# A change to a kernel

A Trainium2 kernel in Tile. Each change is traced through the code before it is run; then its result is given, and at the end why.

## The inputs

From the reference program:

~~~python
D_MODEL = 2048
BATCH = 1
SEQ = 256
DEPTH = 1
MIX_WIDTH = D_MODEL
HEAD_DIM = 128
DSWA_HEADS = (MIX_WIDTH // 2) // HEAD_DIM
DSWA_CONFIGS = ((128, 1), (512, 4), (2048, 16))
ROT_DIM = HEAD_DIM // 4
ROPE_THETA = 500000.0
MLA_HEADS = (MIX_WIDTH // 2) // HEAD_DIM
Q_LORA_RANK = 512
KV_LORA_RANK = 512
QK_NOPE_DIM = 128
QK_ROPE_DIM = 64
V_HEAD_DIM = 128
D_FF = 4 * D_MODEL
Q_BLOCK = 128
NORM_EPS = 1e-6
NEG_INF = -1e30
A_WIDTH = DSWA_HEADS * HEAD_DIM
IN_SPLITS = (A_WIDTH, 2 * A_WIDTH, 3 * A_WIDTH,
             3 * A_WIDTH + Q_LORA_RANK,
             3 * A_WIDTH + Q_LORA_RANK + KV_LORA_RANK)
IN_COLS = 3 * A_WIDTH + Q_LORA_RANK + KV_LORA_RANK + QK_ROPE_DIM
OUT_ROWS = DSWA_HEADS * HEAD_DIM + MLA_HEADS * V_HEAD_DIM
MIX_WIDTH_2 = D_MODEL
ATTN_WIDTH = MIX_WIDTH_2 // 2
ATTN_HEADS = ATTN_WIDTH // HEAD_DIM
KV_HEADS = 2
GQA_GROUP = ATTN_HEADS // KV_HEADS
WINDOW = 128
ATTN_BLOCK = 128
ROPE_THETA_2 = 10000.0
GLA_HEADS = 4
GLA_DECAY_RANK = 16
def setup_inputs(seed=0):
    out = dict(first_inputs(seed))
    for name, value in second_inputs(seed + 1).items():
        if name != "x":
            out[name + "_2"] = value
    return out
def setup_inputs(seed=0):
    import zlib
    import numpy as np
    out = dict(_drawn_inputs(seed))
    spreads = {}
    factors = {'norm1_g_2': 4.58,
     'attn_q_norm_g_2': 8.0,
     'attn_k_norm_g_2': 8.0,
     'attn_sink_2': 8.0,
     'gla_ba_fwd_2': 5.989,
     'gla_ba_bwd_2': 6.583,
     'gla_out_norm_g_2': 8.0,
     'norm2_g_2': 5.801,
     'conv_b_2': 6.298}
    for name, (base, spread) in spreads.items():
        noise = np.random.default_rng([zlib.crc32(name.encode()), seed]).standard_normal(out[name].shape)
        drawn = base * np.exp(spread * noise) if base else spread * noise
        out[name] = __import__('jax').numpy.asarray(drawn.astype(out[name].dtype))
    for name, factor in factors.items():
        out[name] = (out[name] * factor).astype(out[name].dtype)
    return out
~~~

## The kernel

This version passes the check below. Parts that the changes do not touch are left out, as marked.

~~~python
import math
from contextlib import ExitStack
import numpy as np
import concourse.bass as bass
import concourse.tile as tile
from concourse import mybir
from concourse._compat import with_exitstack
F32 = mybir.dt.float32
F32R = mybir.dt.float32r
BF16 = mybir.dt.bfloat16
I32 = mybir.dt.int32
AF = mybir.ActivationFunctionType
ALU = mybir.AluOpType
AX = mybir.AxisListType
PSUM = bass.MemoryType.PSUM
P = 128
T = 256
D = 2048
NC = 16
EPS = 1e-6
NEG = -1e30
G_PRE1, G_CQ, G_CKV, G_PRE2, G_PRE3, G_PRE4, G_BAF, G_BAB, G_CW, G_CB = (
    0, 16, 20, 24, 40, 56, 72, 76, 80, 80 + 264)
G_N = 80 + 352
A_DM, A_DC, A_CM, A_PERM, A_IROW, A_ICOL = 0, 384, 768, 1152, 1280, 1312
A_N = 1313
B_WM, B_COS, B_SIN = 0, 512, 768
B_N = 1024
def _constants():
    i = np.arange(P)[:, None]
    j = np.arange(P)[None, :]
    def causal(f):
        return np.concatenate([f(i, j), f(i + P, j), f(i + P, j + P)], axis=1)
    def count(t, s):
        d = t - s
        c = (d >= 0) & (d <= 128)
        c = c.astype(np.float32) + ((d >= 0) & (d % 4 == 0)) + ((d >= 0) & (d % 16 == 0))
        return c.astype(np.float32)
    cnt = causal(count)
    dmask = np.where(cnt > 0, 0.0, NEG)
    cmask = np.where(causal(lambda t, s: t >= s), 0.0, NEG)
    perm = np.zeros((P, P))
    for b in range(4):
        for r in range(32):
            if b % 2 == 0:
                perm[(b + 1) * 32 + r, b * 32 + r] = -1.0
            else:
                perm[(b - 1) * 32 + r, b * 32 + r] = 1.0
    theta = float(np.float32(500000.0))
    inv16 = theta ** (-np.arange(0, 32, 2) / 32.0)
    inv32 = theta ** (-np.arange(0, 64, 2) / 64.0)
    irow = np.tile(np.concatenate([inv16, inv16])[None, :], (P, 1))
    icol = inv32[np.arange(P) % 32][:, None]
    ca = np.concatenate([dmask, cnt, cmask, perm, irow, icol], axis=1).astype(np.float32)
    wm = []
    for tb in range(2):
        rel = np.arange(T)[None, :] - (tb * P + i)
        wm.append(np.where(np.abs(rel) <= 128, 0.0, NEG))
    inv = (1.0 / (10000.0 ** (np.arange(64) / 64.0)).astype(np.float32)).astype(np.float32)
    cos, sin = [], []
    for tb in range(2):
        ang = (np.arange(P) + tb * P).astype(np.float32)[:, None] * inv[None, :]
        ang = ang.astype(np.float32).astype(np.float64)
        cos += [np.cos(ang), np.cos(ang)]
        sin += [-np.sin(ang), np.sin(ang)]
    cb = np.concatenate(wm + cos + sin, axis=1).astype(np.float32)
    same = (i // 64) == (j // 64)
    mf = (same & (i <= j)).astype(np.int32)
    mb = (same & (i > j)).astype(np.int32)
    cm = np.concatenate([mf, mb], axis=1).astype(np.int32)
    return np.eye(P, dtype=np.float32), ca, cb, cm
WIDTH, RATE1, RATE2 = 2, 2, 2
@with_exitstack
def tile_two_blocks(ctx: ExitStack, tc: tile.TileContext, a: dict, out: bass.AP):
    nc = tc.nc
    wraw = ctx.enter_context(tc.tile_pool(name="wraw", bufs=3))
    whl = ctx.enter_context(tc.tile_pool(name="whl", bufs=6))
    big = ctx.enter_context(tc.tile_pool(name="big", bufs=12))
    cst = ctx.enter_context(tc.tile_pool(name="cst", bufs=1))
    scr = ctx.enter_context(tc.tile_pool(name="scr", bufs=2))
    sml = ctx.enter_context(tc.tile_pool(name="sml", bufs=4))
    psb = ctx.enter_context(tc.tile_pool(name="psb", bufs=5, space=PSUM))
    drm = ctx.enter_context(tc.tile_pool(name="drm", bufs=1, space=bass.MemoryType.DRAM))
    pss = ctx.enter_context(tc.tile_pool(name="pss", bufs=3, space=PSUM))
    def slot(shape, dt, name):
        return big.tile(shape, dt, tag="s8", name=name)
    def scratch(shape, name, dt=F32):
        return scr.tile(shape, dt, tag="t2", name=name, bufs=10)
    def junk():
        return scr.tile([P, 512], BF16, tag="junk", name="junk", bufs=2)
    def col(n, name):
        return sml.tile([P, n], F32, tag="col", name=name, bufs=24)
    def bankb(name):
        return psb.tile([P, 512], F32, tag="b", name=name)
    def banks(name):
        return pss.tile([P, 512], F32, tag="s", name=name)
    def mm(ps, lhsT, rhs, start, stop):
        nc.tensor.matmul(ps, lhsT, rhs, start=start, stop=stop, skip_group_check=True)
    def flip(ps, src, start):
        nc.tensor.matmul(ps, src, ident, start=start, stop=True, is_transpose=True, skip_group_check=True)
    def bcast_rows(src, n):
        return bass.AP(tensor=src.tensor, offset=src.offset, ap=[[0, P], [1, n]])
    ident = cst.tile([P, P], F32, tag="ident", name="ident")
    gains = cst.tile([P, G_N], F32, tag="gains", name="gains")
    mhalf = cst.tile([P, 4], F32, tag="mhalf", name="mhalf")
    hpi = cst.tile([P, 1], F32, tag="hpi", name="hpi")
    one = cst.tile([P, 1], F32, tag="one", name="one")
    nc.sync.dma_start(gains[:, :G_PRE2], a["gains"][:, :G_PRE2])
    nc.vector.memset(mhalf, -0.5)
    nc.vector.memset(one, 1.0)
    nc.vector.memset(hpi, math.pi / 2)
    nc.scalar.activation(junk()[:, :1], one, AF.Square)
    class Side:
        def __init__(self):
            self.todo, self.rate = [], 0
        def add(self, key, gen):
            self.todo.append((key, gen))
        def step(self):
            for i in range(min(WIDTH, len(self.todo))):
                try:
                    next(self.todo[i][1])
                except StopIteration:
                    del self.todo[i]
                    return
        def tick(self):
            for _ in range(self.rate):
                if self.todo:
                    self.step()
        def flush(self, keys=None):
            while any(keys is None or k in keys for k, _ in self.todo):
                self.step()
    side = Side()
    def split(hi, lo, src):
        nc.scalar.copy(hi, src)
        return nc.vector.tensor_sub(lo, src, hi.bitcast(F32))
    def rstd(ss, n, width):
        v = col(n, "v")
        nc.vector.tensor_scalar(v, ss, 1.0 / width, EPS, op0=ALU.mult, op1=ALU.add)
        r = col(n, "r")
        nc.gpsimd.tensor_tensor(r, v, mhalf[:, :n], op=ALU.pow)
        return r
    def token_sum(ps, parts, start, stop):
        n = len(parts)
        for tb in range(2):
            for i, q in enumerate(parts):
                mm(ps[:, tb:tb + 1], q[:, tb * P:(tb + 1) * P], one, start and tb == 0 and i == 0,
                   stop and i == n - 1)
    def new_T(n, name):
        tiles = [slot([P, 4, 2, T], F32R, f"{name}{j}") for j in range((n + 3) // 4)]
        return tiles
    def hl(tiles, c):
        t = tiles[c // 4]
        return t[:, c % 4, 0, :], t[:, c % 4, 1, :]
    def hl2(tiles, c):
        return tiles[c // 4][:, c % 4].rearrange("p a t -> p (a t)")
    def spread(r):
        ps = banks("spr")
        for tb in range(2):
            mm(ps[:, tb * P:(tb + 1) * P], r[:, tb:tb + 1].to_broadcast([P, P]), ident, tb == 0, True)
        return ps[:, :T]
    def gain(g):
        return gains[:, g:g + 1]
    def scaled_split(hi, lo, src, g):
        nc.scalar.activation(hi, src, AF.Copy, scale=g)
        return nc.vector.scalar_tensor_tensor(lo, src, g, hi.bitcast(F32), op0=ALU.mult, op1=ALU.subtract)
    def w_parts(nk, n, loads, pieces=1, first=False, fold=None):
        raw = wraw.tile([P, nk, n], F32, tag="raw", name="raw")
        q = nk // pieces
        for i in range(pieces):
            if first:
                fetch_xT(i, 1)
            for o, m, src in loads:
                nc.sync.dma_start(raw[:, i * q:(i + 1) * q, o:o + m],
                                  src[i * q * P:(i + 1) * q * P].rearrange("(k p) n -> p k n", p=P))
        h = nk // max(2, pieces)
        for i in range(nk // h):
            if first:
                split_xT(i)
            hi = whl.tile([P, h, n], F32R, tag="hi", name="whi")
            lo = whl.tile([P, h, n], F32R, tag="lo", name="wlo")
            r = raw[:, i * h:(i + 1) * h]
            if fold is None:
                split(hi, lo, r)
            else:
                for k in range(h):
                    scaled_split(hi[:, k], lo[:, k], r[:, k], gain(fold + i * h + k))
            yield [(i * h + k, hi[:, k], lo[:, k]) for k in range(h)]
            side.tick()
    def stream(xT, ks, loads_of, ktile=4, before=None, pieces=1, both=False, fold=None):
        nk = len(ks)
        for k0 in range(0, nk, ktile):
            kk = min(ktile, nk - k0)
            if before is not None:
                before(k0)
            for part in w_parts(kk, *loads_of(ks[k0], kk),
                                pieces=pieces if k0 == 0 else 2 if pieces > 1 and k0 == ktile else 1,
                                first=pieces > 1 and k0 == 0, fold=None if fold is None else fold + k0):
                yield [(k0 + k == 0, k0 + k == nk - 1, *hl(xT, ks[k0 + k]),
                        *([hl2(xT, ks[k0 + k])] if both else []), wh, wl) for k, wh, wl in part]
    def rows_mm(ps, tb, part, n=512):
        s = slice(tb * P, (tb + 1) * P)
        o = ps[tb][:, :n]
        for first, last, xh, xl, wh, wl in part:
            mm(o, xh[:, s], wh, first, False)
            mm(o, xh[:, s], wl, False, False)
            mm(o, xl[:, s], wh, False, last)
    def proj_b(xT, ks, loads_of, evac, n=512, before=None, fold=None):
        ps = [bankb(f"pb{tb}") for tb in range(2)]
        for part in stream(xT, ks, loads_of, before=before, fold=fold):
            for e in part:
                for tb in range(2):
                    rows_mm(ps, tb, [e], n)
        for tb in range(2):
            evac(tb, ps[tb])
    TRAIL = LEAD = 8
    def proj_last(xT, ks, loads_of, evac, done0=None, mid=None, before=None):
        ps = [bankb(f"pb{tb}") for tb in range(2)]
        held, k = [], 0
        for part in stream(xT, ks, loads_of, before=before):
            if k < len(ks) - TRAIL:
                for e in part:
                    for tb in range(2):
                        rows_mm(ps, tb, [e])
            else:
                rows_mm(ps, 0, part)
                held.append(part)
            k += len(part)
        evac(0, ps[0])
        if done0:
            done0()
        for i, part in enumerate(held):
            if i == len(held) - 1 and mid:
                mid()
            rows_mm(ps, 1, part)
        evac(1, ps[1])
    def proj_first(xT, ks, loads_of, flips, evac, n=512, fold=None):
        ps = [bankb(f"pb{tb}") for tb in range(2)]
        parts = stream(xT, ks, loads_of, fold=fold)
        got = [next(parts), next(parts)]
        flips(0, 1)
        rows_mm(ps, 0, got[0], n)
        got.append(next(parts))
        flips(0, 2)
        rows_mm(ps, 0, got[1], n)
        got.append(next(parts))
        flips(0, 3)
        rows_mm(ps, 0, got[2], n)
        flips(1, 0)
        rows_mm(ps, 0, got[3], n)
        flips(1, 1)
        rows_mm(ps, 1, got[0], n)
        rows_mm(ps, 1, got[1], n)
        flips(1, 2)
        rows_mm(ps, 1, got[2], n)
        flips(1, 3)
        rows_mm(ps, 1, got[3], n)
        for part in parts:
            for e in part:
                for tb in range(2):
                    rows_mm(ps, tb, [e], n)
        for tb in range(2):
            evac(tb, ps[tb])
    def flipper(hT, src_of, g0=None):
        def flips(tb, j):
            ps = banks("fl")
            src = src_of(tb, j)
            for i in range(4):
                flip(ps[:, i * P:(i + 1) * P], src[:, i * P:(i + 1) * P], i == 0)
            hi = hT[j][:, :, 0, tb * P:(tb + 1) * P]
            lo = hT[j][:, :, 1, tb * P:(tb + 1) * P]
            pv = ps.rearrange("p (c t) -> p c t", t=P)
            if g0 is None:
                split(hi, lo, pv)
            else:
                for i in range(4):
                    scaled_split(hi[:, i], lo[:, i], pv[:, i], gain(g0 + 4 * j + i))
        return flips
    def col4(j):
        return slice(j * 512, (j + 1) * 512)
    def mean_of(ss, n, pre, extra=None):
        t = col(1, "mt")
        nc.vector.reduce_sum(t, ss[:, :n], axis=AX.X)
        if extra is None:
            nc.vector.tensor_scalar(pre, t, 1.0 / D, EPS, op0=ALU.mult, op1=ALU.add)
        else:
            nc.vector.scalar_tensor_tensor(pre, t, 1.0 / D, extra, op0=ALU.mult, op1=ALU.add)
    def last_rstd(ss, pre):
        v = col(1, "lv")
        nc.vector.scalar_tensor_tensor(v, ss, 1.0 / D, pre, op0=ALU.mult, op1=ALU.add)
        r = col(1, "lr")
        nc.gpsimd.tensor_tensor(r, v, mhalf[:, :1], op=ALU.pow)
        return r
    def sum_squares(src, res):
        ss = col(2, "ssq")
        for tb in range(2):
            s4 = col(4, "ss4")
            for j in range(4):
                nc.scalar.activation(junk(), src[tb][:, col4(j)], AF.Square, accum_out=s4[:, j:j + 1])
                yield
            nc.vector.reduce_sum(ss[:, tb:tb + 1], s4, axis=AX.X)
            yield
        res.append(rstd(ss, 2, D))
    def proj_a(xT, ks, loads_of, evac, n=512, ktile=4, before=None, pieces=1):
        ps = [bankb(f"pa{b}") for b in range(n // 256)]
        def body(part):
            for m in range(n // P):
                o = ps[m // 2][:, (m % 2) * T:(m % 2) * T + T]
                c = slice(m * P, (m + 1) * P)
                for first, last, xh, xl, wh, wl in part:
                    mm(o, wh[:, c], xh, first and m % 2 == 0, False)
                    mm(o, wh[:, c], xl, False, False)
                    mm(o, wl[:, c], xh, False, last)
        for part in stream(xT, ks, loads_of, ktile, before, pieces):
            body(part)
        evac(ps)
    turn = [0]
    def proj_m(xT, ks, loads_of, evac, fold=None):
        turn[0] ^= 1
        ps = [banks(f"pm{b}") if turn[0] and b < 3 else bankb(f"pm{b}") for b in range(4)]
        for part in stream(xT, ks, loads_of, both=True, fold=fold):
            for m in range(4):
                c = slice(m * P, (m + 1) * P)
                for first, last, xh, xl, xb, wh, wl in part:
                    mm(ps[m], wh[:, c], xb, first, last)
                    mm(ps[m][:, T:], wl[:, c], xh, False, last)
        for m in range(4):
            evac(m, ps[m][:, :T], ps[m][:, T:])
    def cols_of(w, c0, n=512):
        return lambda k, kk: (n, [(0, n, w[k * P:(k + kk) * P, c0:c0 + n])])
    def evac_hl(dst, c, ps):
        hi, lo = hl(dst, c)
        nc.scalar.copy(hi, ps)
        nc.vector.tensor_sub(lo, ps, hi.bitcast(F32))
    hT = new_T(NC, "hT")
    xT = [slot([P, 8, T], F32, f"xT{j}") for j in range(2)]
    def chunk(tiles, c, n=1):
        t = tiles[c // 8]
        return t[:, c % 8] if n == 1 else t[:, c % 8:c % 8 + n]
    def fetch_xT(k, n):
        nc.sync.dma_start(chunk(xT, k, n), a["xt"][k * P:(k + n) * P, :].rearrange("(k p) t -> p k t", p=P)
                          if n > 1 else a["xt"][k * P:(k + 1) * P, :])
    def split_xT(k):
        scaled_split(*hl(hT, k), chunk(xT, k), gain(G_PRE1 + k))
    def load_xT(k0):
        if k0 == 0:
            return
        for k in range(k0, k0 + 4, 2):
            fetch_xT(k, 2)
        for k in range(k0, k0 + 4):
            split_xT(k)
    def square_stats(src, width, res):
        sq = [slot([P, 8, T], F32, f"sq{j}") for j in range(2)]
        for j in range(2):
# ... lines 354 to 367 left out
        ps = banks("st")
        token_sum(ps, [sq[0][:, 0]], True, True)
        res.append(rstd(ps[:, 0:2], 2, width))
    r1 = []
    ca = cst.tile([P, A_N], F32, tag="cc", name="ca")
    trig = cst.tile([P, 2, T + 32], F32, tag="rot", name="trig")
    sin_t, cos_t = trig[:, 0, :], trig[:, 1, :]
    def load_tables():
# ... lines 376 to 388 left out
        def parts_of(value, bits):
            res = []
            for b in bits:
                if b:
                    e = math.floor(math.log2(value)) - b + 1
                    p = math.floor(value / 2.0 ** e) * 2.0 ** e
                else:
                    p = float(np.float32(value))
                res.append(p)
                value -= p
            return res
        def reduce_by(period, bits):
            kk = scratch([P, T + 32], "kk")
            magic = 12582912.0
            nc.vector.tensor_scalar(kk, ang, 1.0 / period, magic, op0=ALU.mult, op1=ALU.add)
            yield
            nc.vector.tensor_scalar(kk, kk, magic, None, op0=ALU.subtract)
            yield
            for p in parts_of(period, bits):
                nc.vector.scalar_tensor_tensor(ang, kk, -p, ang, op0=ALU.mult, op1=ALU.add)
                yield
        yield from reduce_by(2 * math.pi * 4096, (7, 7, 7, 7, 0))
        yield from reduce_by(2 * math.pi, (8, 12, 0))
        nc.vector.tensor_scalar(ang, ang, math.pi, -math.pi, op0=ALU.min, op1=ALU.max)
        nc.scalar.activation(sin_t, ang, AF.Sin)
        nc.scalar.activation(ang, ang, AF.Abs)
        nc.scalar.activation(cos_t, ang, AF.Sin, bias=hpi, scale=-1.0)
    w_in = a["w_in"]
    def before_first(k0):
        load_xT(k0)
        if k0 == 12:
            nc.sync.dma_start(ident, a["ident"])
            nc.sync.dma_start(ca, a["ca"])
            side.add("r1", square_stats(xT, D, r1))
            side.add("tables", load_tables())
    def latent(c0, g0, name, **kw):
        dst = new_T(4, name)
        rs = []
        def evac(ps):
            sq = [scratch([P, 2, T], "lsq") for _ in range(2)]
            for c in range(4):
                src = ps[c // 2][:, (c % 2) * T:(c % 2) * T + T]
                scaled_split(*hl(dst, c), src, gain(g0 + c))
                nc.scalar.activation(sq[c // 2][:, c % 2], src, AF.Square)
            nc.vector.tensor_add(sq[0], sq[0], sq[1])
            nc.vector.tensor_add(sq[0][:, 0], sq[0][:, 0], sq[0][:, 1])
            rs.append(sq[0])
        def total():
            pst = banks("lst")
            token_sum(pst, [rs[0][:, 0]], True, True)
            ss = col(2, "lss")
            nc.vector.tensor_copy(ss, pst[:, 0:2])
            return ss
        proj_a(hT, range(NC), cols_of(w_in, c0), evac, **kw)
        return dst, total
    def latent_rstd(ss):
        t = col(2, "lt")
        nc.vector.scalar_tensor_tensor(t, r1[0], 1.0 / 512, r1[0], op0=ALU.mult, op1=ALU.mult)
        nc.vector.tensor_mul(t, t, ss)
        r = rstd(t, 2, 1.0)
        nc.vector.tensor_mul(r, r, r1[0])
        return r
    side.rate = 1
    cqT, sum_q = latent(3072, G_CQ, "cqT", before=before_first, pieces=4)
    ckT, sum_kv = latent(3584, G_CKV, "ckT")
# ... lines 454 to 457 left out
    def rope_T(src, dst):
        ps = banks("rp")
        mm(ps[:, :T], perm, src, True, True)
        t = scratch([P, T], "rpt")
        nc.vector.tensor_mul(t, ps[:, :T], sin_t[:, :T])
        nc.vector.tensor_mul(dst, src, cos_t[:, :T])
        nc.vector.tensor_add(dst, dst, t)
# ... lines 465 to 468 left out
    raw = wraw.tile([P, NC, 64], F32, tag="raw", name="raw")
    nc.sync.dma_start(raw, w_in[:, 4096:4160].rearrange("(k p) n -> p k n", p=P))
    ps = bankb("kr")
    for i in range(2):
        hi = whl.tile([P, 8, P], F32R, tag="hi", name="whi")
        lo = whl.tile([P, 8, P], F32R, tag="lo", name="wlo")
        for j in range(2):
            split(hi[:, :, j * 64:(j + 1) * 64], lo[:, :, j * 64:(j + 1) * 64], raw[:, i * 8:(i + 1) * 8])
        for k in range(8):
            xh, xl = hl(hT, i * 8 + k)
            mm(ps[:, :T], hi[:, k], xh, i == 0 and k == 0, False)
            mm(ps[:, :T], hi[:, k], xl, False, False)
            mm(ps[:, :T], lo[:, k], xh, False, i == 1 and k == 7)
    nc.scalar.copy(krT, ps[:, :T])
    def key_rope():
        r1row = scratch([P, T], "r1row")
        nc.scalar.copy(r1row, spread(r1[0]))
        nc.vector.tensor_mul(krT, krT, r1row)
        rope_T(krT, krR)
        for j in range(2):
            nc.vector.memset(krz[j], 0.0)
            nc.vector.tensor_copy(krz[j][j * 64:(j + 1) * 64], krR[j * 64:(j + 1) * 64])
# ... lines 491 to 493 left out
    for pr in range(4):
        raw = wraw.tile([P, 4, 2, 192], F32, tag="raw", name="raw")
# ... lines 496 to 498 left out
        for i in range(2):
            hi = whl.tile([P, 2, 384], F32R, tag="hi", name="whi")
            lo = whl.tile([P, 2, 384], F32R, tag="lo", name="wlo")
            r = raw[:, 2 * i:2 * i + 2]
            for o, m, q in ((0, 128, slice(0, 128)), (256, 64, slice(128, 192))):
                split(hi[:, :, o:o + 2 * m].rearrange("p k (h n) -> p k h n", h=2),
                      lo[:, :, o:o + 2 * m].rearrange("p k (h n) -> p k h n", h=2), r[:, :, :, q])
            for k in range(2):
                xh, xl = hl(cqT, 2 * i + k)
                for m in range(3):
                    o = ps[m // 2][:, (m % 2) * T:(m % 2) * T + T]
                    c = slice(m * P, (m + 1) * P)
                    mm(o, hi[:, k, c], xh, i == 0 and k == 0 and m % 2 == 0, False)
                    mm(o, hi[:, k, c], xl, False, False)
                    mm(o, lo[:, k, c], xh, False, i == 1 and k == 1)
            side.tick()
        if pr == 0:
            rq = latent_rstd(ssq)
# ... lines 517 to 524 left out
    def mix_for(chunk):
        j = chunk // 4
        if j not in mixes:
            mixes[j] = new_T(4, f"mix{j}_")
        return mixes[j]
    def attend(qT, kT, extra, v_of, scale, mask, cnt, chunk):
        ps = banks("sc")
        for i, (o, q0, nk) in enumerate(((0, 0, P), (P, P, T))):
            mm(ps[:, o:o + nk], qT[:, q0:q0 + P], kT[:, :nk], i == 0, extra is None)
            if extra is not None:
                mm(ps[:, o:o + nk], extra[0][:, q0:q0 + P], extra[1][:, :nk], False, True)
        s = scratch([P, 384], "s")
        if extra is None:
            nc.vector.scalar_tensor_tensor(s, ps[:, :384], scale, mask, op0=ALU.mult, op1=ALU.add)
        else:
            for i, r in enumerate((slice(0, P), slice(P, 384))):
                nc.vector.scalar_tensor_tensor(s[:, r], ps[:, r], scale[:, i:i + 1], mask[:, r],
# ... lines 542 to 547 left out
        for i, r in enumerate(rng):
            nc.vector.reduce_max(nm[:, i:i + 1], s[:, r], axis=AX.X, negate=True)
        yield
        e = scratch([P, 384], "e")
        for i, r in enumerate(rng):
            if cnt is None:
                nc.scalar.activation(e[:, r], s[:, r], AF.Exp, bias=nm[:, i:i + 1], accum_out=sm[:, i:i + 1])
            else:
                nc.scalar.activation(e[:, r], s[:, r], AF.Exp, bias=nm[:, i:i + 1])
                nc.vector.scalar_tensor_tensor(e[:, r], e[:, r], 1.0, cnt[:, r], op0=ALU.mult, op1=ALU.mult,
# ... lines 558 to 571 left out
        po = banks("po")
        mm(po[:, :T], v_of(0), pT[:, :T], True, False)
        mm(po[:, P:T], v_of(1), pT[:, T:384], False, True)
        yield
        evac_hl(mix_for(chunk), chunk % 4, po[:, :T])
    def mla(h):
        return attend(qn[:, h, :], kn[:, h, :], (qrT[h // 2], krz[h % 2]),
                      lambda tb: vb[:, tb, h * P:(h + 1) * P], rq,
                      ca[:, A_CM:A_CM + 384], None, 8 + h)
    rkvrow = scratch([P, T], "rkvrow")
    nc.scalar.copy(rkvrow, spread(rkv))
    side.rate = RATE1
    for pr in range(4):
        pk, pv = bankb("pk"), bankb("pv")
# ... lines 586 to 610 left out
    def rope_heads(tb, ps, dst):
        nc.scalar.activation(dst, ps, AF.Copy, scale=r1[0][:, tb:tb + 1])
        xr = dst.rearrange("p (h d) -> p h d", d=P)[:, :, 0:32].rearrange("p h (a b) -> p h a b", b=16)
        s = slice(T + 16 * tb, T + 16 * tb + 16)
        cb_ = cos_t[:, s].unsqueeze(1).unsqueeze(1).to_broadcast([P, 4, 2, 16])
        sb_ = sin_t[:, s].unsqueeze(1).unsqueeze(1).to_broadcast([P, 4, 2, 16])
        t1 = scr.tile([P, 4, 2, 16], F32, tag="rt", name="rt1", bufs=4)
        t2 = scr.tile([P, 4, 2, 16], F32, tag="rt", name="rt2", bufs=4)
        nc.vector.tensor_mul(t1, xr, cb_)
        nc.vector.tensor_mul(t2, xr, sb_)
        nc.vector.tensor_sub(xr[:, :, 0, :], t1[:, :, 0, :], t2[:, :, 1, :])
        nc.vector.tensor_add(xr[:, :, 1, :], t1[:, :, 1, :], t2[:, :, 0, :])
    def heads_T(nat, nh, dst_of):
        for h0 in range(0, nh, 2):
            ps = banks("hT")
            for h in range(2):
                for tb in range(2):
                    flip(ps[:, h * T + tb * P:h * T + (tb + 1) * P],
                         nat[tb][:, (h0 + h) * P:(h0 + h + 1) * P], h == 0 and tb == 0)
            nc.scalar.copy(dst_of(h0), ps.rearrange("p (h t) -> p h t", t=T))
    for nm in ("q", "k"):
        qkT[nm] = slot([P, 8, T], F32, f"a_{nm}T")
    def proj_qk(nm, c0, blk):
        nat = {}
        def evac(tb, ps):
            nat[tb] = scratch([P, 512], "nat")
            rope_heads(tb, ps, nat[tb])
        proj_b(hT, range(NC), cols_of(w_in, c0 + blk * 512), evac)
        heads_T(nat, 4, lambda h0: qkT[nm][:, blk * 4 + h0:blk * 4 + h0 + 2, :])
# ... lines 640 to 643 left out
    def dswa(h):
        return attend(qkT["q"][:, h, :], qkT["k"][:, h, :], None,
                      lambda tb: va[:, tb, h * P:(h + 1) * P], P ** -0.5,
                      ca[:, A_DM:A_DM + 384], ca[:, A_DC:A_DC + 384], h)
# ... lines 648 to 659 left out
    MK = [8, 9, 10, 11, 12, 13, 14, 15, 0, 1, 2, 3, 4, 5, 6, 7]
    mix = [None] * 4
    def need(k0):
        side.flush(MK[k0:k0 + 4])
        for j in mixes:
            mix[j] = mixes[j][0]
    def bank3(ps):
        return ps.rearrange("p (m t) -> p m t", t=T)
    class Post:
        def __init__(self, xN, yg, ss, pre):
            self.xN, self.yg, self.ss, self.pre = xN, yg, ss, pre
        def chain(self, tb):
            r = last_rstd(self.ss[tb][:, 3:4], self.pre[tb])
            for j in range(4):
                x = self.xN[tb][:, col4(j)]
                nc.vector.scalar_tensor_tensor(x, self.yg[tb][:, col4(j)], r, x, op0=ALU.mult, op1=ALU.add)
        def src(self, tb, j):
            return self.xN[tb][:, col4(j)]
    def sums():
        return [col(4, f"ss{tb}") for tb in range(2)], [col(1, f"pre{tb}") for tb in range(2)]
# ... lines 680 to 683 left out
    for g in range(4):
        def evac(tb, ps):
            nc.scalar.activation(junk(), ps, AF.Square, accum_out=ss[tb][:, g:g + 1])
            nc.vector.tensor_mul(yg[tb][:, col4(g)], ps, gp[:, col4(g)])
            if g == 2:
                mean_of(ss[tb], 3, pre[tb])
        if g < 3:
            proj_b(mix, MK, cols_of(a["w_out"], g * 512), evac, before=need)
        else:
            proj_last(mix, MK, cols_of(a["w_out"], g * 512), evac, lambda: post.chain(0), lambda: flips(0, 0))
            post.chain(1)
    r2 = []
    acc = [slot([P, D], F32, f"acc{tb}") for tb in range(2)]
    SB = 16
    ss, pre = sums()
    for sb in range(64 // SB):
# ... lines 700 to 711 left out
        for g in range(SB // 4):
            def evac(m, main, cross):
                uf = scratch([P, T], "uf")
                t = scratch([P, T], "rl")
                nc.scalar.copy(t, cross)
                nc.vector.tensor_add(t, main, t)
                nc.vector.scalar_tensor_tensor(uf, t, 0.0, t, op0=ALU.max, op1=ALU.mult)
                split(*hl(u, 4 * g + m), uf)
            cols = cols_of(a["w_up"], (sb * SB + g * 4) * P)
            if sb == 0 and g == 0:
                uN = {}
                def evac_rows(tb, ps):
                    t = scratch([P, 512], "rl")
                    uN[tb] = scratch([P, 512], "un")
                    nc.scalar.activation(t, ps, AF.Relu)
                    nc.vector.scalar_tensor_tensor(uN[tb], ps, 0.0, t, op0=ALU.max, op1=ALU.mult)
                def flip_rows():
                    f = flipper(u, lambda tb, j: uN[tb])
                    for tb in range(2):
                        f(tb, 0)
                        yield
                proj_first(hT, range(NC), cols, flips, evac_rows, fold=G_PRE2)
                side.rate = 1
                side.add("r2", sum_squares(xN, r2))
                side.add("u", flip_rows())
            else:
                proj_m(hT, range(NC), cols, evac, fold=G_PRE2)
        if sb == 0:
# ... lines 740 to 744 left out
        for g in range(4):
            def evac(tb, ps):
                o = acc[tb][:, col4(g)]
                if sb == 0:
                    nc.scalar.copy(o, ps)
                    return
                nc.vector.tensor_add(o, ps, o)
                if end:
                    nc.scalar.activation(junk(), o, AF.Square, accum_out=ss[tb][:, g:g + 1])
                    nc.vector.tensor_mul(o, o, gp[:, col4(g)])
                    if g == 2:
                        mean_of(ss[tb], 3, pre[tb], e4[:, tb:tb + 1])
            cols = lambda k, kk: (512, [(0, 512, a["w_down"][(sb * SB + k) * P:(sb * SB + k + kk) * P, col4(g)])])
            if end and g == 3:
                proj_last(u, range(SB), cols, evac, lambda: post.chain(0), lambda: flips(0, 0))
                post.chain(1)
            else:
                proj_b(u, range(SB), cols, evac)
    r3 = []
    cb_t = cst.tile([P, B_N], F32, tag="cc", name="cb_t")
    nc.sync.dma_start(cb_t, a["cb"])
    cm_t = cst.tile([P, 2 * P], I32, tag="cm", name="cm_t")
    nc.sync.dma_start(cm_t, a["cm"])
    rows = cst.tile([P, 128 + 128 + 256 + 8], F32, tag="rows", name="rows")
# ... lines 769 to 777 left out
    def swapped(t):
        v = t.rearrange("p (a b) -> p a b", b=64)
        return v[:, ::-1, :]
    rts = cst.tile([P, 2, 2, 2, P], F32, tag="rot", name="rts")
# ... lines 782 to 791 left out
    x2 = drm.tile([T, D], F32, name="x2")
    vg0 = {}
    proj_first(hT, range(NC), cols_of(w_in2, 2560), flips, vg0.__setitem__)
    side.rate = 1
    side.add("r3", sum_squares(xN, r3))
    for tb in range(2):
# ... lines 798 to 835 left out
    def kg_evac(ps):
        for b in range(2):
            nc.vector.tensor_mul(qkg[:, 1, 2 * b:2 * b + 2, :], bank3(ps[b]),
                                 r3row.unsqueeze(1).to_broadcast([P, 2, T]))
    kv = slot([P, 8, T], F32, "kv2")
    kaT = kv[:, 0:2, :]
    vw = kv[:, 2:4, :]
    lrN = kv[:, 4, 0:64].rearrange("p (b n) -> p b n", b=2)
    lrT = kv[0:32, 5, :]
    kan = {tb: scratch([P, 512], "kan") for tb in range(2)}
    pst = [bankb("ka0"), bankb("ka1"), bankb("kb0"), bankb("kb1")]
    psq = [bankb("qg0"), banks("qg1")]
    side.rate = 1
    for k0 in range(0, NC, 4):
        rows_ = slice(k0 * P, (k0 + 4) * P)
        for n, loads in ((272, [(0, 272, w_in2[rows_, 1024:1296])]),
                         (272, [(0, 240, w_in2[rows_, 1296:1536]), (240, 32, w_in2[rows_, 4608:4640])]),
                         (512, [(0, 512, w_in2[rows_, 1536:2048])])):
            for part in w_parts(4, n, loads):
                part = [(k0 + k == 0, k0 + k == NC - 1, *hl(hT, k0 + k), wh, wl) for k, wh, wl in part]
                if n == 512:
                    for m in range(4):
                        o = psq[m // 2][:, (m % 2) * T:(m % 2) * T + T]
                        c = slice(m * P, (m + 1) * P)
                        for first, last, xh, xl, wh, wl in part:
                            mm(o, wh[:, c], xh, first and m % 2 == 0, False)
                            mm(o, wh[:, c], xl, False, False)
                            mm(o, wl[:, c], xh, False, last)
                    continue
                half = 0 if len(loads) == 1 else 1
                for first, last, xh, xl, wh, wl in part:
                    for tb in range(2):
                        o = pst[2 * half + tb][:, :272]
                        s = slice(tb * P, (tb + 1) * P)
                        mm(o, xh[:, s], wh, first, False)
                        mm(o, xh[:, s], wl, False, False)
                        mm(o, xl[:, s], wh, False, last)
    for b in range(2):
        nc.scalar.copy(qkg[:, 0, 2 * b:2 * b + 2, :], bank3(psq[b]))
    nc.vector.scalar_tensor_tensor(qkg[:, 0], qkg[:, 0], P ** -0.5, r3row.unsqueeze(1).to_broadcast([P, 4, T]),
                                   op0=ALU.mult, op1=ALU.mult)
    for tb in range(2):
        for dst, src in ((vw[:, tb, 0:16], pst[tb][:, 256:272]), (vw[:, tb, 16:256], pst[2 + tb][:, 0:240]),
                         (lrN[:, tb, :], pst[2 + tb][:, 240:272])):
            nc.scalar.activation(dst, src, AF.Copy, scale=r3[tb])
    def k_heads():
        for tb in range(2):
            yield from norm_rope("k", tb, pst[tb][:, :256], 2, kan[tb][:, :256])
            yield
        heads_T(kan, 2, lambda h0: kaT)
        ready.append("k")
    ready = []
    side.add("k", k_heads())
    ps = banks("lrT")
    for tb in range(2):
        mm(ps[:32, tb * P:(tb + 1) * P], lrN[:, tb, :], ident, tb == 0, True)
    nc.scalar.copy(lrT, ps[:32, :T])
    zz = slot([P, 4, 2, T], F32, "zz")
    az = slot([P, 4, 2, T], F32, "az")
    def decay():
        for h in range(4):
            ps = banks("z")
            for d in range(2):
                mm(ps[:, d * T:(d + 1) * T], wa2[:, d, h * P:(h + 1) * P], lrT, d == 0, True)
            for d, g0 in ((0, G_BAF), (1, G_BAB)):
                ba = gains[:, g0 + h:g0 + h + 1]
                nc.scalar.activation(az[:, h, d, :], ps[:, d * T:(d + 1) * T], AF.Abs, bias=ba)
                yield
                nc.vector.tensor_scalar(zz[:, h, d, :], ps[:, d * T:(d + 1) * T], ba, 0.0, op0=ALU.add, op1=ALU.min)
        azf = az.rearrange("p h d t -> p (h d t)")
        zzf = zz.rearrange("p h d t -> p (h d t)")
        yield
        pieces = [slice(i * 512, (i + 1) * 512) for i in range(4)]
        for s in pieces:
            ins = nc.scalar.activation(azf[:, s], azf[:, s], AF.Exp, scale=-1.0)
            yield
        for s in pieces:
            with tc.issue_after(ins.ins):
                nc.scalar.activation(azf[:, s], azf[:, s], AF.Ln, bias=one)
            yield
            nc.vector.tensor_sub(zzf[:, s], zzf[:, s], azf[:, s])
        ready.append("z")
    side.rate = RATE2
    side.add("z", decay())
    proj_a(hT, range(NC), cols_of(w_in2, 2048), kg_evac)
    sm64 = misc[:, 0]
    nc.vector.memset(sm64, 1.0)
    nc.vector.memset(sm64[:, 0, 0:T:64], 0.0)
    nc.vector.memset(sm64[:, 1, 63:T:64], 0.0)
    nc.vector.memset(sm64[:, 2, 0:T:128], 0.0)
    nc.vector.memset(sm64[:, 3, 127:T:128], 0.0)
    att = slot([P, 4, 512], F32, "att")
    IG = 1.0 / 16.0
    def gla(h):
        while "z" not in ready:
            yield
        tmp = [slot([P, 4, 2, T], F32, f"gt{j}") for j in range(2)]
        b6 = tmp[0][:, 0]
        b12 = tmp[0][:, 1]
        for i, b in enumerate((b6, b12)):
            yield
            nc.vector.tensor_tensor_scan(b[:, 0, :], sm64[:, 2 * i, :], zz[:, h, 0, :], 0.0,
                                         op0=ALU.mult, op1=ALU.add)
            nc.vector.tensor_tensor_scan(b[:, 1, ::-1], sm64[:, 2 * i + 1, ::-1], zz[:, h, 1, ::-1], 0.0,
                                         op0=ALU.mult, op1=ALU.add)
        yield
        ad = tmp[0][:, 2]
        for d, rf in ((0, 32), (1, 31)):
            bv = b6[:, d, :].rearrange("p (c i) -> p c i", i=64)
            nc.vector.tensor_sub(ad[:, d, :].rearrange("p (c i) -> p c i", i=64), bv,
                                 bv[:, :, rf:rf + 1].to_broadcast([P, 4, 64]))
        qd = ad
        kd = tmp[0][:, 3]
        yield
        nc.scalar.activation(kd, ad, AF.Exp, scale=-IG)
        nc.scalar.activation(qd, ad, AF.Exp, scale=IG)
        yield
        qv = qkg[:, 0, h, :].unsqueeze(1).to_broadcast([P, 2, T])
        kv_ = qkg[:, 1, h, :].unsqueeze(1).to_broadcast([P, 2, T])
        nc.vector.tensor_mul(qd, qd, qv)
        nc.vector.tensor_mul(kd, kd, kv_)
        yield
        qi = tmp[1][:, 0]
        ki = tmp[1][:, 1]
        for i, (b, n) in enumerate(((b6, 64), (b12, 128))):
            bv = b.rearrange("p d (c e i) -> p d c e i", e=2, i=n)
            qv_ = qi[:, i, :].rearrange("p (c e i) -> p c e i", e=2, i=n)
            kv2 = ki[:, i, :].rearrange("p (c e i) -> p c e i", e=2, i=n)
            c = T // (2 * n)
            yield
            nc.scalar.activation(qv_[:, :, 0, :], bv[:, 1, :, 0, :], AF.Exp, scale=IG)
            nc.scalar.activation(qv_[:, :, 1, :], bv[:, 0, :, 1, :], AF.Exp, scale=IG)
            nc.vector.tensor_sub(kv2[:, :, 0, :], bv[:, 0, :, 0, n - 1:n].to_broadcast([P, c, n]), bv[:, 0, :, 0, :])
            nc.vector.tensor_sub(kv2[:, :, 1, :], bv[:, 1, :, 1, 0:1].to_broadcast([P, c, n]), bv[:, 1, :, 1, :])
        yield
        nc.scalar.activation(ki, ki, AF.Exp, scale=IG)
        nc.vector.tensor_mul(qi, qi, qv)
        yield
        nc.vector.tensor_mul(ki, ki, kv_)
        pd, px = banks("pd"), banks("px")
        for d in range(2):
            for b in range(2):
                s = slice(b * P, (b + 1) * P)
                mm(pd[:, d * T + b * P:d * T + (b + 1) * P], kd[:, d, s], qd[:, d, s], d == 0 and b == 0, True)
        yield
        lo_, hi_ = slice(0, P), slice(P, T)
        mm(px[:, 0:128], ki[:, 0, lo_], qi[:, 0, lo_], True, True)
        mm(px[:, 128:256], ki[:, 1, lo_], qi[:, 1, hi_], False, True)
        mm(px[:, 256:384], ki[:, 1, hi_], qi[:, 1, lo_], False, True)
        mm(px[:, 384:512], ki[:, 0, hi_], qi[:, 0, hi_], False, True)
        yield
        nc.scalar.copy(att[:, h, :], px)
        at_h = att[:, h, :]
        yield
        for d in range(2):
            for b in range(2):
                yield
                o = at_h[:, b * 384:b * 384 + P]
                nc.vector.copy_predicated(o, cm_t[:, d * P:(d + 1) * P], pd[:, d * T + b * P:d * T + (b + 1) * P])
    for h in range(4):
# ... lines 996 to 998 left out
    def window(h):
# ... lines 1000 to 1003 left out
        for tb in range(2):
            mm(ps[:, tb * T:(tb + 1) * T], qaT[:, h, tb * P:(tb + 1) * P], kaT[:, g, :], tb == 0, True)
        s = scratch([P, 512], "ws")
        nc.vector.scalar_tensor_tensor(s, ps, P ** -0.5, cb_t[:, B_WM:B_WM + 512], op0=ALU.mult, op1=ALU.add)
# ... lines 1008 to 1043 left out
        def q_heads(blk, src):
            nat = {}
            for tb in range(2):
                nat[tb] = scratch([P, 512], "nat")
                yield from norm_rope("q", tb, src[tb], 4, nat[tb])
                yield
            heads_T(nat, 4, lambda h0: qaT[:, blk * 4 + h0:blk * 4 + h0 + 2, :])
            ready.append(f"q{blk}")
        src = {}
        proj_b(hT, range(NC), cols_of(w_in2, blk * 512), src.__setitem__)
        side.add(f"q{blk}", q_heads(blk, src))
        for h in range(4):
            side.add(4 * blk + h, window(4 * blk + h))
    sg = slot([P, 2, 1024], F32, "sg")
    for blk in range(2):
        def evac(tb, ps):
            o = sg[:, tb, blk * 512:(blk + 1) * 512]
            nc.scalar.activation(o, ps, AF.Silu, scale=r3[tb])
            o = o.rearrange("p (h e) -> p h e", e=T)
            nc.vector.tensor_mul(o, o, go.unsqueeze(1).to_broadcast([P, 2, T]))
        proj_b(hT, range(NC), cols_of(w_in2, 3584 + blk * 512), evac)
    def gla_out(h):
        po = banks("gpo")
        for tb in range(2):
            for sb in range(2):
                mm(po[:, tb * T:(tb + 1) * T], att[:, h, sb * T + tb * P:sb * T + (tb + 1) * P],
                   vg[:, sb, h * 256:(h + 1) * 256], tb == 0 and sb == 0, sb == 1)
        yield
        ss = col(2, "gss")
        for tb in range(2):
            nc.scalar.activation(junk()[:, :T], po[:, tb * T:(tb + 1) * T], AF.Square, accum_out=ss[:, tb:tb + 1])
        yield
        r = rstd(ss, 2, T)
        yield
        og = scratch([P, 2, T], "og")
        for tb in range(2):
            nc.vector.scalar_tensor_tensor(og[:, tb, :], po[:, tb * T:(tb + 1) * T], r[:, tb:tb + 1],
                                           sg[:, tb, h * 256:(h + 1) * 256], op0=ALU.mult, op1=ALU.mult)
        yield
        ps = banks("ogT")
        for c in range(2):
            for tb in range(2):
                flip(ps[:, c * T + tb * P:c * T + (tb + 1) * P], og[:, tb, c * P:(c + 1) * P],
                     c == 0 and tb == 0)
        yield
        mt = mix_for(8 + 2 * h)[0]
        c0 = 2 * (h % 2)
        pv = ps.rearrange("p (c t) -> p c t", t=T)
        nc.scalar.copy(mt[:, c0:c0 + 2, 0, :], pv)
        nc.vector.tensor_sub(mt[:, c0:c0 + 2, 1, :], pv, mt[:, c0:c0 + 2, 0, :].bitcast(F32))
    xN = [slot([P, D], F32, f"xm{tb}") for tb in range(2)]
    for tb in range(2):
        nc.sync.dma_start(xN[tb], x2[tb * P:(tb + 1) * P, :])
    side.flush([f"g{h}" for h in range(4)])
    for h in range(2):
        side.add(8 + h, gla_out(h))
    proj_b(hT, range(NC), cols_of(w_in2, 3072),
           lambda tb, ps: nc.scalar.activation(vg[:, tb, 512:1024], ps, AF.Copy, scale=r3[tb]))
    for h in range(2, 4):
        side.add(8 + h, gla_out(h))
    MK = list(range(NC))
    def need(k0):
        side.flush([k for k in MK[k0:k0 + 4] if k < 8] + [8 + (k - 8) // 2 for k in MK[k0:k0 + 4] if k >= 8])
        for j in mixes:
            mix[j] = mixes[j][0]
    ss, pre = sums()
    hT = new_T(NC, "hT")
    z = {}
    def chain4(tb):
        r = last_rstd(ss[tb][:, 3:4], pre[tb])
        for j in range(4):
            z[tb, j] = scratch([P, 512], "z")
            nc.vector.tensor_scalar(z[tb, j], xN[tb][:, col4(j)], r, None, op0=ALU.mult)
    flips = flipper(hT, lambda tb, j: z[tb, j])
    for g in range(4):
        def evac(tb, ps):
            o = xN[tb][:, col4(g)]
            nc.vector.tensor_add(o, ps, o)
            nc.scalar.activation(junk(), o, AF.Square, accum_out=ss[tb][:, g:g + 1])
            if g == 2:
                mean_of(ss[tb], 3, pre[tb])
        if g < 3:
            proj_b(mix, MK, cols_of(a["w_out_2"], g * 512), evac, before=need)
        else:
            side.rate = 0
            proj_last(mix, MK, cols_of(a["w_out_2"], g * 512), evac, lambda: chain4(0), lambda: flips(0, 0))
            chain4(1)
    DF = 5632
    def conv(ps, cc, dst):
        w = [gains[:, G_CW + i * 88 + cc:G_CW + i * 88 + cc + 1] for i in range(3)]
        b = gains[:, G_CB + cc:G_CB + cc + 1]
        nc.scalar.activation(dst, ps, AF.Identity, bias=b, scale=w[1])
        nc.vector.scalar_tensor_tensor(dst[:, 1:T], ps[:, 0:T - 1], w[0], dst[:, 1:T], op0=ALU.mult, op1=ALU.add)
        nc.vector.scalar_tensor_tensor(dst[:, 0:T - 1], ps[:, 1:T], w[2], dst[:, 0:T - 1], op0=ALU.mult, op1=ALU.add)
    c0 = 0
    for sbn in (16, 16, 12):
        u = new_T(sbn, "u2")
        last = c0 + sbn == 44
        for g in range(sbn // 2):
            gv = {}
            f0 = (c0 + 2 * g) * P
            def loads(k, kk):
                r = slice(k * P, (k + kk) * P)
                return 512, [(0, T, a["w_up_2"][r, f0:f0 + T]), (T, T, a["w_up_2"][r, DF + f0:DF + f0 + T])]
            def gate(m, main, u=u, gv=gv, g=g, c0=c0):
                val, c = m // 2, m % 2
                if c == 0:
                    gv[val] = scratch([P, 512], "gv")
                t = gv[val]
                conv(main, val * 44 + c0 + 2 * g + c, t[:, c * T:c * T + T])
                if c == 0:
                    return
                if not val:
                    nc.scalar.activation(t, t, AF.Silu)
                    return
                nc.vector.tensor_mul(t, gv[0], t)
                hi = u[g // 2][:, 2 * (g % 2):2 * (g % 2) + 2, 0, :]
                lo = u[g // 2][:, 2 * (g % 2):2 * (g % 2) + 2, 1, :]
                split(hi, lo, t.rearrange("p (m t) -> p m t", t=T))
            def evac(m, main, cross):
                us = scratch([P, T], "us")
                nc.scalar.copy(us, cross)
                nc.vector.tensor_add(us, main, us)
                gate(m, us)
            if c0 + g == 0:
                uN = {}
                def evac_rows(tb, ps):
                    uN[tb] = scratch([P, 512], "un")
                    nc.scalar.copy(uN[tb], ps)
                def flip_rows(gate=gate):
                    for b in range(2):
                        ps = banks("fu")
                        for m in range(2):
                            for tb in range(2):
                                flip(ps[:, m * T + tb * P:m * T + (tb + 1) * P],
                                     uN[tb][:, (2 * b + m) * P:(2 * b + m + 1) * P], m == 0 and tb == 0)
                        yield
                        for m in range(2):
                            gate(2 * b + m, ps[:, m * T:(m + 1) * T])
                            yield
                proj_first(hT, range(NC), loads, flips, evac_rows, fold=G_PRE4)
                side.rate = 1
                side.add("u", flip_rows())
            else:
                proj_m(hT, range(NC), loads, evac, fold=G_PRE4)
        side.flush()
        for g in range(4):
            def evac(tb, ps):
                o = xN[tb][:, col4(g)]
                for i in range(2 if last and g == 3 else 1):
                    n = 256 if last and g == 3 else 512
                    s = slice(i * n, (i + 1) * n)
                    nc.vector.tensor_add(o[:, s], ps[:, s], o[:, s])
                    if last:
                        nc.sync.dma_start(out[tb * P:(tb + 1) * P, g * 512 + i * n:g * 512 + (i + 1) * n], o[:, s])
            cols = lambda k, kk: (512, [(0, 512, a["w_down_2"][(c0 + k) * P:(c0 + k + kk) * P, col4(g)])])
            if last and g == 3:
                proj_last(u, range(sbn), cols, evac)
            else:
                proj_b(u, range(sbn), cols, evac)
        c0 += sbn
_WEIGHTS = ("w_in", "w_uq", "w_ukv", "w_out", "w_up", "w_down", "w_in_2", "w_out_2", "w_up_2", "w_down_2",
            "gla_wa2_fwd_2", "gla_wa2_bwd_2")
_ROWS = ("attn_q_norm_g_2", "attn_k_norm_g_2", "gla_out_norm_g_2",
         "attn_sink_2", "norm_attn_post", "norm_mlp_post")
_COLS = ("norm_attn_pre", "q_latent_norm", "kv_latent_norm", "norm_mlp_pre", "norm1_g_2", "norm2_g_2",
         "gla_ba_fwd_2", "gla_ba_bwd_2", "conv_w_2", "conv_b_2")
def kernel(**inputs):
# ... lines 1212 to 1226 left out
    for name, v in arrays.items():
        feed[f"in_{name}"] = v
        aps[name] = nc.dram_tensor(f"in_{name}", v.shape, mybir.dt.from_np(v.dtype), kind="ExternalInput").ap()
    out = nc.dram_tensor("out_0", (T, D), F32, kind="ExternalOutput").ap()
# ... lines 1231 to 1235 left out
~~~

## The check

Each version is built for the chip and then run in the instruction-level simulator with its race detector on. The run must end, and the outputs must be finite and agree with the reference within bounds. A version can fail by a data race, a semaphore race, a deadlock, NaN or inf, wrong values, a read of memory that it has not written, or a refusal by the build. The simulator fills memory that was never written with NaN and refuses most reads of bytes that still belong to an earlier tile. Tile gives a tile its slot at its first write; tiles of one tag take their slots in the order in which the code first writes them, while other ready work may be reordered; a deadlock over slots is found when the kernel is built.

## Change 1, to the kernel above

~~~diff
--- before.py
+++ after.py
@@ -69,7 +69,7 @@
     mb = (same & (i > j)).astype(np.int32)
     cm = np.concatenate([mf, mb], axis=1).astype(np.int32)
     return np.eye(P, dtype=np.float32), ca, cb, cm
-WIDTH, RATE1, RATE2 = 2, 2, 2
+WIDTH, RATE1 = 2, 2
 @with_exitstack
 def tile_two_blocks(ctx: ExitStack, tc: tile.TileContext, a: dict, out: bass.AP):
     nc = tc.nc
@@ -112,7 +112,7 @@
     nc.scalar.activation(junk()[:, :1], one, AF.Square)
     class Side:
         def __init__(self):
-            self.todo, self.rate = [], 0
+            self.todo, self.rate, self.fine = [], 0, False
         def add(self, key, gen):
             self.todo.append((key, gen))
         def step(self):
@@ -184,8 +184,10 @@
             else:
                 for k in range(h):
                     scaled_split(hi[:, k], lo[:, k], r[:, k], gain(fold + i * h + k))
-            yield [(i * h + k, hi[:, k], lo[:, k]) for k in range(h)]
-            side.tick()
+            step = 1 if side.fine else h
+            for k0 in range(0, h, step):
+                yield [(i * h + k, hi[:, k], lo[:, k]) for k in range(k0, k0 + step)]
+                side.tick()
     def stream(xT, ks, loads_of, ktile=4, before=None, pieces=1, both=False, fold=None):
         nk = len(ks)
         for k0 in range(0, nk, ktile):
@@ -915,7 +917,7 @@
             yield
             nc.vector.tensor_sub(zzf[:, s], zzf[:, s], azf[:, s])
         ready.append("z")
-    side.rate = RATE2
+    side.fine, side.rate = True, 2
     side.add("z", decay())
     proj_a(hT, range(NC), cols_of(w_in2, 2048), kg_evac)
     sm64 = misc[:, 0]
@@ -1125,7 +1127,7 @@
         if g < 3:
             proj_b(mix, MK, cols_of(a["w_out_2"], g * 512), evac, before=need)
         else:
-            side.rate = 0
+            side.rate, side.fine = 0, False
             proj_last(mix, MK, cols_of(a["w_out_2"], g * 512), evac, lambda: chain4(0), lambda: flips(0, 0))
             chain4(1)
     DF = 5632
~~~

### Trace

1. The diff, in order.
 - Hunk 1: `RATE2` leaves the module constants; `WIDTH` and `RATE1` stay 2.
 - Hunk 2: `Side` gains `fine`, initially False.
 - Hunk 3: the `w_parts` yield becomes a loop over `k0` with `step = 1 if side.fine else h`, ticking after each piece. It touches views of `hi`/`lo` only.
 - Hunk 4: before `decay` is queued, `side.fine, side.rate = True, 2`.
 - Hunk 5: before the last `w_out_2` projection, `side.rate, side.fine = 0, False`.
 - No tile, tag, shape or bank is added. What changes is how far side generators are written out relative to the main stream.

2. Names. The printed code used `RATE2` only in the line now replaced, and `side.rate = RATE1` still resolves. `fine` is set in `__init__` before any `w_parts` runs. Inside `w_parts` the new `k0` is local; `stream` has its own `k0` in another function. The list comprehension reads `i`, `h` and the local `k0`, and it is built at the yield, so nothing binds late.

3. Pieces by hand. For nk=4, pieces=1: h = 4 // 2 = 2. With `fine` False, step=2 gives range(0,2,2), one yield of k=0,1 and one tick, as before. With `fine` True and i=0: yields (0), (1); i=1: yields (2), (3). Indices i*h+k are 0..3, each once. In the last ktile of 16, `k0 + k == nk - 1` is true for 12+3 only. The `first`/`last` flags come from the index, not the piece size, so they hold.

4. Does any consumer depend on two k per part? `proj_first` takes four parts and pairs them with `flips`; with one-k parts it could read hT chunks before a flip wrote them. Its printed calls are the `w_up` one and the 2560 one, both before `fine` becomes True, and the `w_up_2` one after it is False again. `proj_last` for `w_out_2` begins after `side.rate, side.fine = 0, False`, and its generator is created inside that call. So its `held` list keeps 8 chunks as 4 parts of two, within the 6 `hi` and 6 `lo` slots. The 272-column loop also precedes the switch. Neither is reached by one-k parts.

5. PSUM flags in `proj_a(hT, ..., 2048)`, n=512, two banks. Before, m=0 ran k=0,1 and then m=1 ran k=0,1. Now k=0 runs m=0..3, then k=1. At k=0, m=0 has start True and clears the bits of the whole bank `pa0`. m=1 has start False and finds its columns' bits clear, so it overwrites. At k=1 no start occurs, so both halves add. The Trainium skill's page on PSUM allows exactly this: `first_mm` only on the first matmul issued in the bank, groups in disjoint columns. m=2,3 repeat it in `pa1`. At k=15 all four finish. `proj_b` already goes chunk by chunk, so its sums keep their order.

6. The hi/lo slots: could a tick between chunk 0 and chunk 1 release or replace `whi`? The split of the whole half is written before the first yield, and the chunk-1 matmuls are traced as further accessors of the same tile. Side generators allocate no `whl` tile. The release waits for the last accessor.

7. Side progress. In this `proj_a` the main stream formerly made 8 ticks of 2 steps, 16; now 16 ticks, 32. `decay` needs about 18 resumptions (8 in the head loop, one after it, 4 Exp, 4 Ln, and the end). It is queued behind `k` and `WIDTH` is 2, so it can finish inside `proj_a`, where formerly it could not. Does it read anything defined later? It reads `wa2`, `lrT`, `gains`, `zz`, `az`, `one`; `lrT` is copied before the add, while the load of `wa2` is in a left-out part. `k_heads` reads `pst`, whose matmuls are already written. Both are sound when run early.

8. `gla` reads `qkg[:, 1]`, written by `kg_evac`, and `sm64`, set by memsets. The four heads are evidently queued in the left-out lines following `for h in range(4):`, after `proj_a`, the memsets and the `att` declaration. No extra tick can move them ahead. `q_heads` and `window` are queued after their `proj_b`; `gla_out(2)` and `gla_out(3)` after the projection that fills `vg[:, tb, 512:1024]`. Since every task is added after its main-stream inputs, and `ready` marks what `decay`, `k_heads` and `q_heads` write, doubling ticks should not create an unwritten read in the printed code. `window` and `norm_rope` are partly left out.

9. PSUM slots. `pst` and `qg0` fill the five `b` slots; `pa0`, `pa1` need two. The evacuations to `vw` and `lrN` read `kb0`, `kb1`, and `qkg` copies read `qg0`, all written earlier, so three can free without `k_heads`. Later `src` of blk 0 and blk 1 hold four, and the `sg` projections need readers in `q_heads` to finish. More ticks write those sooner, which lowers that pressure. Main projections in the fine region take only `bankb`; side work after `lrT` takes `banks`. A faster side cannot take the main stream's banks.

10. Tag `s8`, 12 slots. Could earlier side writes form a cycle? Before `qaT` is written: hT 4, vg, qkg, misc, kv2, zz, att give 10 as far as printed, and one `gla` pair makes 12; `az` has gone after `decay`. A second head's pair then waits for the first head, which does not depend on it.

11. The harder case is `heads_T` for `qaT`, holding up to two `s` banks while `qaT` waits for a `gt` slot and a `gla` head needs `pd` and `px` from the three. That needs a q task written before the last head's `pd`. `step` takes the first two tasks; g0 and g1 advance together, then g2 and g3. When g2 stops, `step` returns, and g3 stops almost at once. So q0 is met after g3's matmuls when pairs are aligned. `decay` finishing early leaves a pair starting together, so alignment is kept. A leftover `k` could skew it, and `norm_rope`'s step count is partly left out.

12. xN against mix: four fine projections give about 128 steps before the xN loads, so windows may write mix0 and mix1 first. xN then waits for `qaT`, `kv2` or hT to free. Only the `w_out_2` evacuations read xN, and the remaining windows do not depend on it. The need closes on work written earlier.

13. Weighing. Arithmetic, flags and indices are unchanged, and all part-size-sensitive callers run with `fine` False. The riskiest effect is slot order under a faster side queue; the two-at-a-time `step` and the separate `bankb`/`banks` pools close it as far as printed. If anything failed, a slot deadlock would be met first, at the build. The forecast is a pass.

Verdict before the run: it passes the check (chance of passing: 86 in 100).

### Result

The version passed the check. It also gave the right result on a Trainium2 chip.

## Why change 1 passed

A near version deadlocked:

~~~text
DeadlockException: Deadlock detected!
Tile gt1_10366 (needed by I-10463, InstActivation from kernel.py::968) is waiting for a slot of tag 's8' of pool 'big' (bufs=12); all of that tag's slots are held by gt0_10365, gt0_10367, gt0_10369, hT0_8563, hT1_8564, hT2_8565, hT3_8566, kv2_9476, misc_9195, qkg_9475, vg_9208, zz_10006.
Tile pb1_11056 (needed by I-11066, InstMatmult from kernel.py::98) is waiting for a slot of tag 'b' of pool 'psb' (bufs=5); all of that tag's slots are held by pb0_10569, pb0_10769, pb0_11055, pb1_10570, pb1_10770.
[cut]
~~~

From that version to this one:

~~~diff
--- before.py
+++ after.py
@@ -70,5 +70,5 @@
     cm = np.concatenate([mf, mb], axis=1).astype(np.int32)
     return np.eye(P, dtype=np.float32), ca, cb, cm
-WIDTH, RATE1, RATE2 = 2, 2, 2
+WIDTH, RATE1 = 2, 2
 @with_exitstack
 def tile_two_blocks(ctx: ExitStack, tc: tile.TileContext, a: dict, out: bass.AP):
@@ -113,9 +113,9 @@
     class Side:
         def __init__(self):
-            self.todo, self.rate, self.fine, self.width = [], 0, False, WIDTH
+            self.todo, self.rate, self.fine = [], 0, False
         def add(self, key, gen):
             self.todo.append((key, gen))
         def step(self):
-            for i in range(min(self.width, len(self.todo))):
+            for i in range(min(WIDTH, len(self.todo))):
                 try:
                     next(self.todo[i][1])
@@ -918,5 +918,5 @@
             nc.vector.tensor_sub(zzf[:, s], zzf[:, s], azf[:, s])
         ready.append("z")
-    side.fine, side.width = True, 3
+    side.fine, side.rate = True, 2
     side.add("z", decay())
     proj_a(hT, range(NC), cols_of(w_in2, 2048), kg_evac)
@@ -1128,5 +1128,5 @@
             proj_b(mix, MK, cols_of(a["w_out_2"], g * 512), evac, before=need)
         else:
-            side.rate, side.fine, side.width = 0, False, WIDTH
+            side.rate, side.fine = 0, False
             proj_last(mix, MK, cols_of(a["w_out_2"], g * 512), evac, lambda: chain4(0), lambda: flips(0, 0))
             chain4(1)
~~~

The tightest place is tag `s8`, twelve slots. When the `gla` heads first write, nine are held: four hT, vg, qkg, misc, kv2 and zz. Each head writes `gt0` first, through the scans, and `gt1` only several yields later.

`for i in range(min(WIDTH, len(self.todo)))` with `WIDTH` 2 lets two heads advance together. Two `gt0` and the first head's `gt1` make 9 + 2 + 1 = 12. The second head's `gt1` waits, but the first head can finish its `pd` and `px` matmuls without `att` and so release its pair. Finer pieces and `side.rate` 2 change how often steps run, not how many heads one step advances.

The near version set `side.width` to 3 and left `side.rate` at 1. Its message lists the same nine holders plus gt0_10365, gt0_10367 and gt0_10369, with gt1_10366 waiting at an `InstActivation`: 9 + 3 = 12, and no head can get its `gt1`. The second wait, pb1_11056, likely follows from it: four of the five `b` banks belong to two earlier projections, whose readers are held up, and the fifth is the waiting projection's own `pb0`.

The rule, slots given at first write in code order, is the checker's; the counts come from code and message. The pieces themselves are safe because chunk indices still set `start`.

The trace in hindsight. The forecast was right. Step 13 decided it with "the two-at-a-time `step`", but never counted three heads against the slots.

Step 10 is false: "zz, att give 10". `att` is first written by `nc.scalar.copy(att[:, h, :], px)`, after the pairs, and the message does not list it, so nine are held. "one `gla` pair makes 12" is false too: 9 + 2 = 11, and the second head's `gt0` makes 12. "A second head's pair then waits" is false: its `gt0` is written before the first head's `gt1`.

Steps 8 and 11 rest on left-out lines; step 11 and step 12 left slot and bank doubts, which the pass settles for this build. Step 4's aside that with one-k parts `proj_first` "could read hT chunks before a flip wrote them" is false: its first four parts would be chunks 0 to 3, all in `hT[0]`, which `flips(0, 0)` and `flips(1, 0)` write before the matmuls that read them. Step 12's "Only the `w_out_2` evacuations read xN" is false too: `chain4` and the `w_down_2` evacuations also read it, though later, so its conclusion does not change. Steps 3, 5, 7 and 9 recount correctly.

To carry over. When a change alters how many interleaved generators advance together, count the tag's slots at each tile's first write, with every live generator holding its first tile and none its second. Check that one generator can still get its second tile and finish.
